# A change to a kernel

A Trainium2 kernel in raw Bass. Each change is traced through the code before it is run; then its result is given, and at the end why.

## The inputs

From the reference program:

~~~python
D_MODEL = 1024
BATCH = 1
SEQ = 512
DEPTH = 2
F32 = jnp.float32
GRID_W = 64
HEAD_DIM = 64
BRANCH_WIDTH = 256
N_BRANCHES = 4
LN_EPS = 1e-5
RMS_EPS = 1e-6
HY_WIDTH = 256
HY_ORDER = 2
HY_POS_EMB = 33
HY_FILT_HID = 64
HY_TARGET = 1e-2
HY_SHORT_DECAY_PCT = 0.3
HY_LONG_DECAY_PCT = 1.5
DIL_GROUPS = ((128, 1), (512, 4), (2048, 16))
DIL_N_GROUPS = 3
DIL_HEADS_PER_GROUP = 4
DIL_N_HEADS = DIL_N_GROUPS * DIL_HEADS_PER_GROUP
DIL_WIDTH = DIL_N_HEADS * HEAD_DIM
DIL_BLOCK = 128
S5_WIDTH = 256
S5_GROUP = 16
S5_N_GROUPS = S5_WIDTH // S5_GROUP
S5_STATE = 64
S5_DT_MIN = 1e-3
S5_DT_MAX = 1e-1
GQA_HEADS = 4
GQA_KV_HEADS = 2
GQA_WIDTH = GQA_HEADS * HEAD_DIM
GQA_KV_WIDTH = GQA_KV_HEADS * HEAD_DIM
GQA_BLOCK = 128
ROPE_THETA = 10000.0
IN_SPLITS = (3 * HY_WIDTH, 3 * DIL_WIDTH, S5_WIDTH, GQA_WIDTH, GQA_KV_WIDTH, GQA_KV_WIDTH, N_BRANCHES * D_MODEL)
N_IN = sum(IN_SPLITS)
N_EXPERTS = 16
EC_CAPACITY = 2
EXPERT_FF = 1024
DN_ALPHA = (2 * DEPTH) ** 0.25
~~~

The reference program's inputs, by name, type and shape:

~~~text
x: float32 [1, 512, 1024]
ln_in_g: float32 [1024]
ln_in_b: float32 [1024]
w_in: float32 [2, 1024, 7936]
hy_conv_w: float32 [2, 3, 768]
hy_conv_b: float32 [2, 768]
hy_w1: float32 [2, 33, 64]
hy_b1: float32 [2, 64]
hy_w2: float32 [2, 64, 64]
hy_b2: float32 [2, 64]
hy_w3: float32 [2, 64, 1024]
hy_freq: float32 [2, 2, 64]
hy_bias: float32 [2, 2, 256]
s5_lam_re: float32 [2, 2, 16, 64]
s5_lam_im: float32 [2, 2, 16, 64]
s5_log_dt: float32 [2, 2, 16]
s5_b_re: float32 [2, 2, 16, 64, 16]
s5_b_im: float32 [2, 2, 16, 64, 16]
s5_c_re: float32 [2, 2, 16, 16, 64]
s5_c_im: float32 [2, 2, 16, 16, 64]
s5_d: float32 [2, 256]
s5_glu_w: float32 [2, 256, 256]
s5_glu_b: float32 [2, 256]
gqa_q_norm: float32 [2, 64]
gqa_k_norm: float32 [2, 64]
w_branch: float32 [2, 4, 256, 1024]
w_out: float32 [2, 1024, 1024]
ln1_g: float32 [2, 1024]
ln1_b: float32 [2, 1024]
router_w: float32 [2, 1024, 16]
exp_w_gate: float32 [2, 16, 1024, 1024]
exp_w_up: float32 [2, 16, 1024, 1024]
exp_w_down: float32 [2, 16, 1024, 1024]
ln2_g: float32 [2, 1024]
ln2_b: float32 [2, 1024]
~~~

## The kernel

This version passes the check below. Parts that the changes do not touch are left out, as marked.

~~~python
import math
from contextlib import ExitStack
import numpy as np
import concourse.bass as bass
from concourse import mybir
F32 = mybir.dt.float32
F32R = mybir.dt.float32r
ALU = mybir.AluOpType
ACT = mybir.ActivationFunctionType
AX = mybir.AxisListType
P = 128
SEQ, DM, DEPTH = 512, 1024, 2
NT = SEQ // P
ND = DM // P
HD = 64
HYW, S5W = 256, 256
DILH, GROUPS, SLOTS = 12, 3, 4
# ... lines 18 to 20 left out
CW = 256
# ... lines 22 to 27 left out
FIRST_CHUNKS = [S50, GQ0, GK0, HY0, HY0 + 1, HY0 + 2]
SECOND_CHUNKS = list(range(DQ0, S50))
BRANCHES = [0, 2, 1, 3]
GATE_CHUNKS = [GATE0 + 4 * b + q for b in BRANCHES for q in range(4)]
RING = 4
SLOTS_E = 8
WB = 2
SPLIT_CHUNKS = SECOND_CHUNKS + GATE_CHUNKS
OUT_CHUNKS = DM // CW
N_FIRST, N_SECOND, N_GATE = len(FIRST_CHUNKS), len(SECOND_CHUNKS), len(GATE_CHUNKS)
PER_LAYER = N_FIRST + N_SECOND + N_GATE + OUT_CHUNKS
# ... lines 39 to 84 left out
        self.eng, self.sem, self.n = eng, sem, 0
# ... lines 86 to 108 left out
for _step, _i in FIRST_STEPS:
    UNIT_NAMES += {
        "mlp": [("mlp", _i)],
        "filter": [("filter", _i, 0), ("filter", _i, 1)],
        "norm": [("norm",)],
        "spectrum": [("spectrum", _i, 0), ("spectrum", _i, 1)],
        "nyquist": [("nyquist",)],
        "tokens": [("tokens", _i)],
        "forward": [("forward", _i, f) for f in range(NT)],
        "back": [("back", _i, c) for c in range(2)],
# ... lines 119 to 121 left out
SECOND_STEPS = [("split", 0), ("split", 1)] + [("halves", _c) for _c in range(ND)] + [("table", 8), ("rms", 0)]
# ... lines 123 to 132 left out
SECOND_STEPS += [("project", 8), ("output", 15), ("values", 8), ("split", 2 * N_SECOND), ("split", 2 * N_SECOND + 1), ("gelu", 0), ("glu", 0), ("glu", 1)]
HEADS = [g * SLOTS + s for s in range(SLOTS) for g in range(GROUPS)]
UNITS = []
for _n in range(DILH + GQH):
    UNITS += [(_n, None)] if _n < DILH and HEADS[_n] >= SLOTS else [(_n, _b) for _b in range(NT)]
N_UNITS = len(UNITS)
UNITS_BY = [sum(1 for _u in UNITS if _u[0] <= _n) for _n in range(DILH + GQH)]
N_DIL = UNITS_BY[DILH - 1]
GATE_UNITS = [_w for _w in range(2, N_DIL - 2) if _w % 3 != 0] + list(range(N_DIL + 1, N_UNITS, 2))
ATTEND_STEPS = []
for _w in range(N_UNITS + 2):
    if _w < N_UNITS:
        ATTEND_STEPS.append(("scores", _w))
    if _w < 2:
        ATTEND_STEPS += [("move", 2 * _w), ("move", 2 * _w + 1)]
    if _w in GATE_UNITS:
        _g = GATE_UNITS.index(_w)
        ATTEND_STEPS += [("gate", _g), ("split", _g + 2)]
    if 1 <= _w <= N_UNITS:
        ATTEND_STEPS.append(("turn", _w - 1))
    if _w >= 2:
        ATTEND_STEPS.append(("mix", _w - 2))
        _n = UNITS[_w - 2][0]
        if _n < DILH and _n % GROUPS == GROUPS - 1:
            ATTEND_STEPS.append(("combine", _n // GROUPS))
    if _w == N_DIL + 4:
        ATTEND_STEPS += [("features", (1, 0)), ("features", (1, 1))]
_gates = len(GATE_UNITS)
for _i in range(_gates, 2 * N_GATE):
# ... lines 162 to 167 stand in the diff
    g = {k: np.asarray(v) for k, v in inputs.items()}
    L = DEPTH
    d = {k: g[k] for k in ("ln_in_g", "ln_in_b", "w_in", "hy_w1", "hy_w2", "hy_w3", "w_branch", "w_out",
                           "ln1_g", "ln1_b", "router_w", "exp_w_gate", "exp_w_up", "exp_w_down", "ln2_g", "ln2_b")}
    d["x"] = g["x"][0]
    cols = lambda a: a.reshape(L, -1, P).transpose(0, 2, 1)
    d["hy_cols"] = np.stack([g["hy_freq"][:, 0], g["hy_freq"][:, 1], g["hy_b1"], g["hy_b2"]], -1)
    d["hy_conv"] = np.stack([cols(g["hy_conv_w"][:, 0]), cols(g["hy_conv_w"][:, 1]), cols(g["hy_conv_w"][:, 2]),
                             cols(g["hy_conv_b"])], -1)
    d["hy_bias_row"] = g["hy_bias"].reshape(L, 512)
    d["s5_dcol"] = cols(g["s5_d"])
    d["s5_glu_bcol"] = cols(g["s5_glu_b"])
    d["s5_glu_w"] = g["s5_glu_w"]
    tiles = lambda a: a.reshape(L, 2, 2, 4, P).transpose(0, 4, 2, 1, 3).reshape(L, P, S5_TILES)
    dt = np.repeat(g["s5_log_dt"][..., None], HD, axis=-1)
    d["s5_par"] = np.stack([tiles(g["s5_lam_re"]), tiles(g["s5_lam_im"]), tiles(dt)], 2).transpose(0, 1, 2, 3)
    bt = np.zeros((L, S5_TILES, P, 2, P), np.float32)
    ct = np.zeros((L, P, 2, S5_TILES, 32), np.float32)
    for part, (b, c) in enumerate(((g["s5_b_re"], g["s5_c_re"]), (g["s5_b_im"], g["s5_c_im"]))):
        for n in range(S5_TILES):
            jc, dr, jj = n // 8, n % 8 // 4, n % 4
# ... lines 189 to 195 left out
def build(nc, A, out, stage=99, depth=DEPTH):
    ctx = ExitStack()
    sems = []
    def sem(name):
        s = ctx.enter_context(nc.semaphore(name))
        sems.append(s)
        return s
    K = 1024
    class Area:
        def __init__(self, base, end):
            self.base, self.end = base, end
        def take(self, name, shape, dtype=F32):
            n = (4 * int(np.prod(shape[1:])) + 31) // 32 * 32
            a = nc.alloc_sbuf_tensor_at(name, shape, dtype, offset=FLOOR + self.base)
            self.base += n
            assert self.base <= self.end, (name, self.base, self.end)
            return a
    FLOOR = (nc.sbuf_base + 31) // 32 * 32
    END = 207 * K
    assert FLOOR + END <= nc.sbuf_usable_end
    m = Area(0, END)
    hT = m.take("hT", [P, ND, SEQ])
    ring = m.take("ring", [P, RING, ND, CW])
    ident = m.take("ident", [P, P])
    y_at = m.base
# ... lines 221 to 233 left out
    base = m.base
# ... lines 235 to 247 left out
    s5_end = m.base
# ... lines 249 to 254 left out
    z0_at = m.base
    z0 = m.take("z0", [P, NT, HYW])
    x1 = m.take("x1", [P, NT, HYW])
    share = m.base
    m = Area(z0_at, share)
# ... lines 260 to 262 left out
    m = Area(share, END)
# ... lines 264 to 274 left out
    m = Area(share, END)
# ... lines 276 to 278 left out
    prod = nc.alloc_sbuf_tensor_at("prod", [P, 4, NT, HYW], F32, offset=FLOOR + share)
    assert m.base <= END
    m = Area(s5_end, END - 8 * K)
# ... lines 282 to 285 left out
    kg = m.take("kg", [P, SEQ])
    attend_at = m.base
    gnorm = m.take("gnorm", [P, 6 * HD])
    rcos = m.take("rcos", [P, NT, HD])
    rsin = m.take("rsin", [P, NT, HD])
    gluw = m.take("gluw", [P, 2, S5W])
    glub = m.take("glub", [P, 2])
    ra_at = m.base
    ra = m.take("ra", [P, NT, 6 * HD])
    rb = m.take("rb", [P, NT, 6 * HD])
    vt = m.take("vt", [P, 2, SEQ])
    m = Area(ra_at, END - 8 * K)
    zg = m.take("zg", [P, 2, SEQ])
    zs = m.take("zs", [P, 2, SEQ])
    m = Area(0, 16 * K)
    h_lower = m.take("h_lower", [P, ND, SEQ], F32R)
    h_upper0 = Area(END - 8 * K, END).take("h_upper0", [P, ND // 2, SEQ], F32R)
    h_upper1 = Area(y_at + 8 * K, y_at + 16 * K).take("h_upper1", [P, ND // 2, SEQ], F32R)
    m = Area(16 * K, 48 * K)
    graw = m.take("graw", [P, 2, ND, CW])
    gsplit = m.take("gsplit", [P, 2, 2, ND, P], F32R)
# ... lines 307 to 313 stand in the diff
    m = Area(attend_at, END - 8 * K)
    pT = m.take("pT", [P, 2, SEQ])
    wb = m.take("wb", [P, WB, 2, CW])
    th = m.take("th", [P, 2, SEQ])
    term = m.take("term", [P, SEQ])
    yt = m.take("yt", [P, NT, 256])
    obuf = m.take("obuf", [P, 3, 4, HD])
    low = m.take("low", [P, 64])
    ssum = m.take("ssum", [P, 64])
# ... lines 323 to 328 stand in the diff
    accx = m.take("accx", [P, NT, DM])
    ering = [m.take(f"ering{i}", [P, 4, DM]) for i in range(6)]
    ering.append(nc.alloc_sbuf_tensor_at("ering6", [P, 4, DM], F32, offset=FLOOR))
    ering.append(nc.alloc_sbuf_tensor_at("ering7", [P, 4, DM], F32, offset=FLOOR + y_at))
    lng = m.take("lng", [P, DM])
    lnb = m.take("lnb", [P, DM])
    lnst = m.take("lnst", [P, NT, 12])
    lnmv = m.take("lnmv", [P, NT, 2])
    lnrs = m.take("lnrs", [P, NT])
    lnsh = m.take("lnsh", [P, NT])
    rmax = m.take("rmax", [P, NT])
    rw = m.take("rw", [P, ND, NE])
    m = Area(y_at, y_at + 16 * K)
    affT = m.take("affT", [NE, SEQ])
    work = m.take("work", [NE, SEQ])
    gt = m.take("gt", [NE, SEQ])
    eq = m.take("eq", [NE, SEQ])
    top8 = m.take("top8", [NE, 8])
    left = m.take("left", [NE, 1])
    m = Area(16 * K, 48 * K)
    xs = m.take("xs", [P, ND, P])
# ... lines 350 to 357 left out
    acc = ctx.enter_context(nc.psum_tensor("acc", [P, 2, 512], F32))
    pair = ctx.enter_context(nc.psum_tensor("pair", [P, 2, 512], F32))
# ... lines 360 to 362 left out
    acc_full, acc_free = sem("acc_full"), sem("acc_free")
# ... lines 364 to 381 left out
    glu_in = sem("glu_in")
    rms_sum = sem("rms_sum")
    rms_root = sem("rms_root")
    rope_done = sem("rope_done")
    heads_full = sem("heads_full")
    heads_free = sem("heads_free")
    glu_z = sem("glu_z")
    glu_full = sem("glu_full")
    glu_gate = sem("glu_gate")
    glu_out = sem("glu_out")
    low_done = sem("low_done")
    exp_done = sem("exp_done")
    turn_full = sem("turn_full")
    turn_out = sem("turn_out")
    mix_full = sem("mix_full")
    score_full = sem("score_full")
    comb_arg = sem("comb_arg")
    comb_exp = sem("comb_exp")
    gate_out = sem("gate_out")
    side_full = sem("side_full")
    side_free = sem("side_free")
# ... lines 403 to 408 stand in the diff
             self.stored) = self.all = [sem(name + n) for n in ("_loaded", "_var", "_root", "_scale", "_normed",
                                                                "_product", "_out", "_full", "_free", "_stored")]
    norm_1, norm_2 = Norm("norm_1"), Norm("norm_2")
    dve_link5 = sem("dve_link5")
    x_in = sem("x_in")
    consts = sem("consts")
    rw_in = sem("rw_in")
    route_full = sem("route_full")
    route_arg = sem("route_arg")
    route_exp = sem("route_exp")
    route_soft = sem("route_soft")
    route_turned = sem("route_turned")
    aff_out = sem("aff_out")
    pos_ready = sem("pos_ready")
    pos_turned = sem("pos_turned")
    pos_out = sem("pos_out")
    slots_in = sem("slots_in")
    gather_full = sem("gather_full")
    xs_out = sem("xs_out")
    pgT_full = sem("pgT_full")
    pgT_out = sem("pgT_out")
    spread_full = sem("spread_full")
    spread_free = sem("spread_free")
    hid_out = sem("hid_out")
    silu_out = sem("silu_out")
    oute_out = sem("oute_out")
    hidT_full = sem("hidT_full")
    hidT_out = sem("hidT_out")
    chosen = sem("chosen")
    b_in = [sem(f"b_in{i}") for i in range(2)]
    far_in = [sem(f"far_in{i}") for i in range(2)]
# ... lines 440 to 449 stand in the diff
                                                    spread_free, hid_out, silu_out, oute_out, hidT_full, hidT_out, chosen]
    C = A["const"]
    def chunk_arrived(eng, n):
        eng.wait_ge(ring_in[n % RING], 16 * (n // RING + 1))
    def b_load(sp, l, n):
        if n >= 2:
            sp.wait_ge(bu_full, n - 1)
        sp.dma_start(bT[:, n % 2], A["s5_b"][l, n]).then_inc(b_in[n % 2], 16)
    def ring_loads(sp, l, first, count):
        for n in range(first, first + count):
            if n >= RING:
                sp.wait_ge(acc_full, 2 * (n - RING + 1))
            src = A["w_in"][l].rearrange("(c p) n -> p c n", p=P)[:, :, FIRST_CHUNKS[n] * CW:(FIRST_CHUNKS[n] + 1) * CW]
            sp.dma_start(ring[:, n % RING], src).then_inc(ring_in[n % RING], 16)
    def raw_load(sp, l, m):
        if m < 2:
            last = max(n for n in range(N_FIRST) if n % RING == m)
            sp.wait_ge(acc_full, 2 * last + 2)
        else:
            sp.wait_ge(split_low, 2 * (m - 2) + 2)
        c = SPLIT_CHUNKS[m]
        src = A["w_in"][l].rearrange("(c p) n -> p c n", p=P)[:, :, c * CW:(c + 1) * CW]
        sp.dma_start(graw[:, m % 2], src).then_inc(graw_in[m % 2], 16)
    def raw_half(g):
        return graw[:, g // 2 % 2, :, g % 2 * P:(g % 2 + 1) * P]
    def split_upper(act, g):
        act.wait_ge(graw_in[g // 2 % 2], 16 * (g // 4 + 1))
        if g >= 2:
            act.wait_ge(acc_full, 2 * N_FIRST + g - 1)
        act.activation(gsplit[:, g % 2, 0], raw_half(g), ACT.Copy).then_inc(split_up, 1)
    def split_lower(eng, g):
        eng.wait_ge(split_up, g + 1)
        eng.tensor_tensor(gsplit[:, g % 2, 1], raw_half(g), gsplit[:, g % 2, 0], ALU.subtract).then_inc(split_low, 1)
    def three_passes(pe, out_, a, b, first, last):
        pe.matmul(out_, a[0], b[0], start=first, stop=False)
        pe.matmul(out_, a[0], b[1], start=False, stop=False)
        return pe.matmul(out_, a[1], b[0], start=False, stop=last)
    def split_features(pe, g, uppers):
        for c in range(ND):
            if g == 0:
                pe.wait_ge(halves_low, c + 1)
            w = [gsplit[:, g % 2, part, c, :] for part in range(2)]
# ... lines 492 to 504 stand in the diff
                           start=(c == 0), stop=(c == ND - 1))
        return mm
    def project_tokens(pe, n, j):
        for q in range(2):
            t = 2 * j + q
            for c in range(ND):
                mm = pe.matmul(acc[:, j, q * CW:(q + 1) * CW], hT[:, c, t * P:(t + 1) * P],
                               ring[:, n % RING, c, :], start=(c == 0), stop=(c == ND - 1))
        return mm
    def project(pe, n, by_tokens):
        chunk_arrived(pe, n)
        for j in range(2):
            if n >= 1:
                pe.wait_ge(acc_free, 2 * (n - 1) + j + 1)
            mm = (project_tokens if by_tokens else project_features)(pe, n, j)
            mm.then_inc(acc_full, 1)
    def apart(a):
        return a.rearrange("p (m t) -> p t m", t=NT)
    def s5_inputs(pe, n):
        jc, d = n // 8, n % 8 // 4
# ... lines 525 to 540 left out
    def s5_turns(act, n):
        if n >= 1:
            act.wait_ge(tabled, n)
        act.activation(turn[:, :], iota[:, :], ACT.Copy, scale=par[:, 7, n:n + 1]).then_inc(turned, 1)
# ... lines 545 to 551 left out
    def s5_fractions(dve, n, link):
# ... lines 553 to 555 left out
        link(dve.tensor_scalar(frac[:, :], turn[:, :], ROUND, ROUND, ALU.add, ALU.subtract))
        dve.tensor_tensor(frac[:, :], turn[:, :], frac[:, :], ALU.subtract).then_inc(fracted, 1)
    def s5_scan(dve, n, link):
# ... lines 559 to 566 left out
        link(dve.tensor_tensor(rot[:, 0, 1], rot[:, 0, 1], rot[:, 1, 0], ALU.subtract))
# ... lines 568 to 576 left out
        dve.tensor_tensor(xx[:, 0], rot[:, 0, 0], rot[:, 1, 1], ALU.subtract)
# ... lines 578 to 598 left out
    def first_programs(l, block):
# ... lines 600 to 635 left out
        def _(act):
# ... lines 637 to 645 left out
            for step, i in FIRST_STEPS:
                if step == "project":
                    for j in range(2):
                        act.wait_ge(acc_full, 2 * i + j + 1)
                        if i == 0:
                            ins = act.activation(uT[:, j, :], acc[:, j, :], ACT.Copy)
                        elif i <= 2:
                            ins = act.activation(gtok[:, 2 * j:2 * j + 2, (i - 1) * CW:i * CW],
                                                 acc[:, j, :].rearrange("p (q n) -> p q n", q=2), ACT.Copy)
                        else:
# ... lines 656 to 658 left out
                            ins = act.activation(hyT[:, 2 * (i - 3) + j, 1:SEQ + 1], acc[:, j, :], ACT.Copy)
# ... lines 660 to 678 left out
                elif step == "spectrum":
                    act.wait_ge(kre_raw, i + 1)
                    link(act.activation(kre[:, i, :], kre[:, i, :], ACT.Copy, scale=wf[:, i:i + 1]))
                    if i == 3:
                        act.sem_inc(kre_ready, 1)
                elif step == "tokens":
                    bank = unit_full(act, ("tokens", i))
                    dst = (z0, x1)[i // 2][:, 2 * (i % 2):2 * (i % 2) + 2, :]
                    ins = act.activation(dst, bank.rearrange("p (q n) -> p q n", q=2), ACT.Copy)
                    unit_read(act, link, ins, ("tokens", i))
                    act.sem_inc(tokens_out, 1)
                elif step == "forward":
                    for f in range(NT):
# ... lines 692 to 694 left out
                        ins = act.activation(spec[:, f, :, :], bank.rearrange("p (q n) -> p q n", q=2), ACT.Copy)
# ... lines 696 to 698 left out
        def _(dve):
# ... lines 700 to 707 left out
            link(dve.tensor_scalar(pr(8), pr(7), ROUND, ROUND, ALU.add, ALU.subtract))
            link(dve.tensor_tensor(pr(7), pr(7), pr(8), ALU.subtract))
# ... lines 710 to 727 left out
            link(dve.tensor_tensor(pr(15), pr(15), pr(9), ALU.subtract))
# ... lines 729 to 738 left out
            link.mark(dve.tensor_tensor(cr, r4[0], r4[1], ALU.subtract))
            link(dve.scalar_tensor_tensor(ci, r4[2], -1.0, r4[3], ALU.mult, ALU.subtract))
            for step, i in FIRST_STEPS:
# ... lines 742 to 748 left out
                elif step == "mlp":
# ... lines 750 to 754 left out
                    link(dve.tensor_scalar(sq[0:HD, 1, :], sq[0:HD, 0, :], ROUND, ROUND, ALU.add, ALU.subtract))
                    dve.tensor_tensor(sq[0:HD, 1, :], sq[0:HD, 0, :], sq[0:HD, 1, :], ALU.subtract).then_inc(mlp_arg, 1)
                elif step == "filter":
# ... lines 758 to 768 left out
                    link(dve.tensor_tensor(fb[:, i, :], fa[:, i, :], bwd[:, :], ALU.subtract))
# ... lines 770 to 819 left out
                elif step == "product":
# ... lines 821 to 832 left out
                    link.mark(dve.tensor_tensor(prod[:, 0], prod[:, 0], prod[:, 1], ALU.subtract))
# ... lines 834 to 933 left out
    def second_block(l):
        with nc.Block() as block:
            @block.sync
            def _(sp):
# ... lines 938 to 942 left out
                for m in range(2, N_SECOND + 2):
# ... lines 944 to 947 left out
            def _(pool):
                for g in range(2 * N_SECOND + 2):
# ... lines 950 to 955 left out
            def _(act):
                link = Link(act, act_link2)
                for step, i in SECOND_STEPS:
                    if step == "project":
                        for j in range(2):
                            act.wait_ge(acc_full, 2 * (N_FIRST + i) + j + 1)
                            c = i
                            if c < 3:
# ... lines 964 to 966 left out
                                link.mark(act.activation(tiles(qd[0:HD, 2 * (2 * c + j), :]), apart(acc[0:HD, j, :]), ACT.Copy, scale=-(HD ** -0.5)))
                                ins = act.activation(tiles(qd[HD:P, 2 * (2 * c + j) + 1, :]), apart(acc[HD:P, j, :]), ACT.Copy, scale=-(HD ** -0.5))
                            elif c == 3:
                                ins = act.activation(kd[:, j, :], acc[:, j, :], ACT.Copy)
                            elif c < 6:
                                ins = act.activation(kd[:, 2 * (c - 3) + j, :].rearrange("p (t m) -> p t m", t=NT), apart(acc[:, j, :]), ACT.Copy)
                            else:
                                if c > 6:
                                    act.wait_ge(values_full, 2 * (c - 7) + j + 1)
                                ins = act.activation(vt[:, j, :], acc[:, j, :], ACT.Copy)
                            ins.then_inc(acc_free, 1)
                            if 2 * i + j + 2 < 2 * N_SECOND:
                                split_upper(act, 2 * i + j + 2)
                    elif step == "halves":
                        act.activation((h_upper0, h_upper1)[i // 4][:, i % 4, :], hT[:, i, :], ACT.Copy).then_inc(halves_up, 1)
# ... lines 982 to 989 left out
                    elif step == "heads":
# ... lines 991 to 993 left out
                        if i < 2:
                            link.mark(act.activation(qg[0:HD, i, :], misc[0:HD, i % 2, :], ACT.Copy, scale=-(HD ** -0.5)))
                            ins = act.activation(qg[HD:P, i + 2, :], misc[HD:P, i % 2, :], ACT.Copy, scale=-(HD ** -0.5))
                        else:
                            ins = act.activation(kg[:, :], misc[:, i % 2, :], ACT.Copy)
                        ins.then_inc(heads_free, 1)
                    elif step == "values":
                        for j in range(2):
                            act.wait_ge(values_full, 2 * (i - 6) + j + 1)
                            at = (i - 6) * CW + j * P
                            act.activation(vd[:, :, at:at + P], misc[:, j, :].rearrange("p (t n) -> p t n", t=NT), ACT.Copy).then_inc(values_out, 1)
# ... lines 1005 to 1014 left out
            def _(dve):
                link = Link(dve, dve_link2)
                for step, i in SECOND_STEPS:
# ... lines 1018 to 1024 left out
                    elif step == "halves":
                        dve.wait_ge(halves_up, i + 1)
                        dve.tensor_tensor(h_lower[:, i, :], hT[:, i, :], (h_upper0, h_upper1)[i // 4][:, i % 4, :], ALU.subtract).then_inc(halves_low, 1)
# ... lines 1028 to 1065 left out
            def _(pe):
                for step, i in SECOND_STEPS:
                    if step == "project":
                        for g in (2 * i, 2 * i + 1):
                            pe.wait_ge(split_low, g + 1)
                            pe.wait_ge(acc_free, 2 * N_FIRST + g - 1)
                            split_features(pe, g, (h_upper0, h_upper1)).then_inc(acc_full, 1)
# ... lines 1073 to 1084 left out
                    elif step == "values":
                        pe.wait_ge(acc_free, 2 * (N_FIRST + i) + 2)
# ... lines 1087 to 1103 left out
    def attend_block(l):
        with nc.Block() as block:
            @block.sync
            def _(sp):
                def gate_loads(n):
                    if n >= 2:
                        raw_load(sp, l, N_SECOND + n)
                    if n >= WB:
                        sp.wait_ge(side_full, SIDE[("gate", 2 * (n - WB) + 1)] + 1)
                    br, c = BRANCHES[n // 4], n % 4
                    src = A["w_branch"][l, br].rearrange("(k p) n -> p k n", p=P)[:, :, c * CW:(c + 1) * CW]
                    sp.dma_start(wb[:, n % WB], src).then_inc(wb_in[n % WB], 16)
                def far_load(n):
                    if n >= 2:
                        sp.wait_ge(low_done, UNITS_BY[n - 2])
                    sp.dma_start(far[:, n % 2, :], C["c_far"][HEADS[n]]).then_inc(far_in[n % 2], 16)
                far_load(0)
                for n in range(WB):
                    gate_loads(n)
                far_load(1)
                for step, i in ATTEND_STEPS:
                    if step == "scores":
                        n = UNITS[i][0]
                        if i + 1 == UNITS_BY[n] and n + 2 < DILH:
# ... lines 1128 to 1135 stand in the diff
                    if step == "scores":
                        act.wait_ge(low_done, i + 1)
                        if i >= 2:
                            act.wait_ge(turn_full, i - 1)
                        n, b = UNITS[i]
                        src = sm if n < DILH else pair
                        if b is None:
                            for t in range(NT):
                                keys = slice(t * P, (t + 1) * P)
                                ins = act.activation(pr[:, i % 2, keys], src[:, i % 2, keys], ACT.Exp, scale=-1.0,
                                                     bias=low[:, 4 * n + t:4 * n + t + 1], accum_out=ssum[:, 4 * n + t:4 * n + t + 1])
                        else:
                            at = slice(4 * n + b, 4 * n + b + 1)
# ... lines 1149 to 1154 stand in the diff
                        split_upper(act, 2 * N_SECOND + i)
                    elif step == "turn":
                        act.wait_ge(turn_full, i + 1)
                        if i >= 2:
                            act.wait_ge(mix_full, i - 1)
                        act.activation(pT[:, i % 2, :], ys[:, i % 2, :], ACT.Copy).then_inc(turn_out, 1)
                    elif step == "combine":
                        act.wait_ge(comb_arg, i + 1)
                        act.activation(ew[:, :], ew[:, :], ACT.Exp).then_inc(comb_exp, 1)
                    elif step == "gate":
                        n, j = N_FIRST + N_SECOND + i // 2, i % 2
                        act.wait_ge(acc_full, 2 * n + j + 1)
                        if i >= 2:
                            act.wait_ge(gate_out, i - 1)
                        act.activation(th[:, j, :], acc[:, j, :], ACT.Tanh, scale=0.5).then_inc(acc_free, 1)
            @block.vector
            def _(dve):
                link = Link(dve, dve_link3)
                for step, i in ATTEND_STEPS:
                    if step == "scores":
                        n, b = UNITS[i]
                        dve.wait_ge(score_full, i + 1)
                        if n < DILH:
                            dve.wait_ge(far_in[n % 2], 16 * (n // 2 + 1))
                            if i >= 2:
                                dve.wait_ge(exp_done, i - 1)
                            if b is None:
                                v = sm[:, i % 2, :].rearrange("p (t m) -> p t m", t=NT)
                                link(dve.tensor_tensor(v, pair[:, i % 2, :].rearrange("p (t m) -> p t m", t=NT),
                                                       far[:, n % 2, 0:P].unsqueeze(1).to_broadcast([P, NT, P]), ALU.add))
                                dve.tensor_reduce(low[:, 4 * n:4 * n + 4], v, AX.X, ALU.min).then_inc(low_done, 1)
                            else:
                                dve.tensor_tensor_reduce(out=sm[:, i % 2, :], in0=pair[:, i % 2, :],
                                                         in1=far[:, n % 2, NT - 1 - b:NT - 1 - b + SEQ], scale=1.0, scalar=3e38,
# ... lines 1189 to 1194 stand in the diff
                        n = UNITS[i][0]
                        dve.wait_ge(mix_full, i + 1)
                        own = HD * (HEADS[n] % 2 if n < DILH else (n - DILH) // 2)
                        bank = misc[:, 0, :].rearrange("p (b d) -> p b d", d=P)[:, :, own:own + HD]
                        if n < DILH:
                            link(dve.tensor_copy(obuf[:, n % 3], bank))
                        else:
                            h = n - DILH
                            dve.wait_ge(exp_done, i + 1)
                            link(dve.reciprocal(rs[:, :], ssum[:, 4 * n:4 * n + 4]))
                            link(dve.tensor_tensor(yt[:, :, h * HD:(h + 1) * HD], bank, rs[:, :].unsqueeze(2).to_broadcast([P, 4, HD]), ALU.mult))
                        dve.sem_inc(o_free, 1)
                    elif step == "combine":
                        lo = low[:, 12 * i:12 * i + 12]
                        dve.wait_ge(exp_done, UNITS_BY[GROUPS * i + GROUPS - 1])
                        link(dve.tensor_tensor(rs[:, :], lo[:, 0:4], lo[:, 4:8], ALU.min))
                        link(dve.tensor_tensor(rs[:, :], rs[:, :], lo[:, 8:12], ALU.min))
                        v3 = lambda a: a.rearrange("p (g b) -> p g b", g=3)
                        link(dve.tensor_tensor(v3(ew[:, :]), rs[:, :].unsqueeze(1).to_broadcast([P, 3, 4]), v3(lo), ALU.subtract))
                        dve.sem_inc(comb_arg, 1)
# ... lines 1215 to 1234 left out
                    elif step == "gate":
                        br, d = i // 8, i % 8
                        dve.wait_ge(acc_free, 2 * (N_FIRST + N_SECOND) + i + 1)
                        dve.wait_ge(side_full, SIDE[("gate", i)] + 1)
                        if br == 0:
                            link(dve.scalar_tensor_tensor(merged[:, d, :], th[:, i % 2, :], 1.0, misc[:, 1, :], ALU.add, ALU.mult))
                            dve.sem_inc(side_free, 1)
                        else:
                            link(dve.scalar_tensor_tensor(term[:, :], th[:, i % 2, :], 1.0, misc[:, 1, :], ALU.add, ALU.mult))
                            dve.sem_inc(side_free, 1)
                            link(dve.tensor_tensor(merged[:, d, :], merged[:, d, :], term[:, :], ALU.add))
                        if br == 3:
                            link(dve.tensor_scalar(merged[:, d, :], merged[:, d, :], 0.5, None, ALU.mult))
                        dve.sem_inc(gate_out, 1)
            @block.tensor
            def _(pe):
                for step, i in ATTEND_STEPS:
# ... lines 1252 to 1275 left out
                    elif step == "mix":
# ... lines 1277 to 1290 left out
                        mm.then_inc(mix_full, 1)
# ... lines 1292 to 1300 left out
                    elif step == "gate":
                        n, j = N_FIRST + N_SECOND + i // 2, i % 2
                        g = 2 * N_SECOND + i
                        pe.wait_ge(split_low, g + 1)
                        if i == 0:
                            pe.wait_ge(moved, 4)
                        pe.wait_ge(acc_free, 2 * N_FIRST + g - 1)
                        split_features(pe, g, (h_upper0, h_upper1_moved)).then_inc(acc_full, 1)
                        br = BRANCHES[i // 8]
                        if j == 0:
                            pe.wait_ge(wb_in[i // 2 % WB], 16 * (i // 2 // WB + 1))
                        if SIDE[("gate", i)] >= 1:
                            pe.wait_ge(side_free, SIDE[("gate", i)])
                        for k in range(2):
                            mm = pe.matmul(misc[:, 1, :], wb[:, i // 2 % WB, k, j * P:(j + 1) * P], yT[br][:, k, :], start=(k == 0), stop=(k == 1))
# ... lines 1316 to 1346 left out
    def norm_scalar(act, z, x, lag):
        for stage_, t in norm_order([("root", 0), ("apply", 0), ("copy", lag)]):
# ... lines 1349 to 1354 left out
            else:
                for s in range(2):
                    act.wait_ge(z.full, 2 * t + s + 1)
                    act.activation(hT[:, 4 * s:4 * s + 4, t * P:(t + 1) * P], misc[:, s, :].rearrange("p (c n) -> p c n", c=4),
                                   ACT.Copy).then_inc(z.free, 1)
# ... lines 1360 to 1381 left out
    def expert_load(sp, l, i, u):
        w, q, half = USES[u]
        k, n = slot(i, u)
        if n >= 2:
            sp.wait_ge(slot_used[k], n - 1)
        src = A[w][l, 2 * i + q].rearrange("(c p) n -> p c n", p=P)[:, 4 * half:4 * half + 4, :]
        sp.dma_start(ering[k][:, :, :], src).then_inc(slot_in[k], 16)
    def start_block():
        z = norm_1
        with nc.Block() as block:
            @block.sync
            def _(sp):
                for t in range(NT):
                    sp.dma_start(h[:, t, :], A["x"][t * P:(t + 1) * P, :]).then_inc(rows_in[t], 16)
# ... lines 1396 to 1402 left out
                pool.memset(half_pi[:, :], math.pi / 2)
                pool.memset(eps_ln[:, :], LN_EPS).then_inc(consts, 1)
                pool.memset(eps_rms[:, :], RMS_EPS)
                norm_pool(pool, z)
            @block.scalar
            def _(act):
                act.wait_ge(consts, 1)
                norm_scalar(act, z, h, 1)
            @block.vector
            def _(dve):
                norm_vector(dve, Link(dve, dve_link4), z, h, 1, lambda t, s: dve.wait_ge(rows_in[t], 16))
            @block.tensor
            def _(pe):
                pe.wait_ge(x_in, 32)
                for t in range(NT):
                    turn_tile(pe, z, t)
    def finish_block(l):
        z = norm_1
        with nc.Block() as block:
            @block.sync
            def _(sp):
# ... lines 1424 to 1430 stand in the diff
            @block.gpsimd
            def _(pool):
                norm_pool(pool, z)
            @block.scalar
            def _(act):
                norm_scalar(act, z, h, 1)
                act.wait_ge(route_arg, 1)
                act.activation(aff[:, :, :], aff[:, :, :], ACT.Exp).then_inc(route_exp, 1)
                act.wait_ge(route_turned, 1)
                act.activation(affT[:, :], pair[0:NE, 1, :], ACT.Copy).then_inc(aff_out, 1)
                for t in range(NT):
                    act.activation(accx[:, t, :], h[:, t, :], ACT.Copy, scale=ALPHA)
                act.wait_ge(pos_turned, 1)
                act.activation(posT[:, :, :], pair[:, 0, 0:NT * NE].rearrange("p (t e) -> p t e", e=NE), ACT.Copy).then_inc(pos_out, 1)
            @block.vector
            def _(dve):
                link = Link(dve, dve_link4)
                def residual(t, s):
                    u = 2 * (N_FIRST + N_SECOND + N_GATE) + 2 * t + s
                    if t == 0 and s == 0:
                        dve.wait_ge(x_in, 16)
                    dve.wait_ge(acc_full, u + 1)
                    hs = h[:, t, s * 512:(s + 1) * 512]
                    link(dve.scalar_tensor_tensor(hs, hs, ALPHA, acc[:, s, :], ALU.mult, ALU.add))
# ... lines 1455 to 1459 left out
                link(dve.tensor_tensor(aff[:, :, :], lg, rmax[:, :].unsqueeze(2).to_broadcast([P, NT, NE]), ALU.subtract))
                dve.sem_inc(route_arg, 1)
                dve.wait_ge(route_exp, 1)
                link(dve.tensor_reduce(rmax[:, :], aff[:, :, :], AX.X, ALU.add))
                link(dve.reciprocal(rmax[:, :], rmax[:, :]))
                link(dve.tensor_tensor(aff[:, :, :], aff[:, :, :], rmax[:, :].unsqueeze(2).to_broadcast([P, NT, NE]), ALU.mult))
                dve.sem_inc(route_soft, 1)
                dve.wait_ge(aff_out, 1)
                for r in range(CAP // 8):
                    src = affT if r == 0 else work
                    link(dve.max(top8[:, :], src[:, :]))
                    if r < CAP // 8 - 1:
                        link(dve.match_replace(work[:, :], top8[:, :], src[:, :], -1.0))
                kth = top8[:, 7:8]
                every = wide(ones[0:NE, 0:1], SEQ)
                link.mark(dve.tensor_scalar(gt[:, :], affT[:, :], kth, None, ALU.is_gt))
                link(dve.tensor_scalar(eq[:, :], affT[:, :], kth, None, ALU.is_equal))
                link.mark(dve.tensor_reduce(left[:, :], gt[:, :], AX.X, ALU.add))
                link(dve.tensor_tensor_scan(work[:, :], every, eq[:, :], 0.0, ALU.mult, ALU.add))
                link(dve.tensor_scalar(left[:, :], left[:, :], -1.0, float(CAP), ALU.mult, ALU.add))
                link(dve.scalar_tensor_tensor(eq[:, :], work[:, :], left[:, 0:1], eq[:, :], ALU.is_le, ALU.mult))
                link(dve.tensor_tensor(gt[:, :], gt[:, :], eq[:, :], ALU.add))
                link(dve.tensor_tensor_scan(work[:, :], every, gt[:, :], 0.0, ALU.mult, ALU.add))
# ... lines 1483 to 1498 stand in the diff
                    for k in range(ND):
                        mm = pe.matmul(pair[:, 0, t * NE:(t + 1) * NE], hT[:, k, t * P:(t + 1) * P], rw[:, k, :], start=(k == 0), stop=(k == ND - 1))
                    return mm
                out_tile(0)
                out_tile(1)
                turn_tile(pe, z, 0)
                out_tile(2)
                pe.wait_ge(rw_in, 16)
                route_tile(0)
                turn_tile(pe, z, 1)
                out_tile(3)
                route_tile(1)
                turn_tile(pe, z, 2)
                route_tile(2)
                turn_tile(pe, z, 3)
                mm = route_tile(3)
                mm.then_inc(route_full, 1)
                pe.wait_ge(route_soft, 1)
                for t in range(NT):
                    mm = pe.transpose(pair[0:NE, 1, t * P:(t + 1) * P], aff[:, t, :], ident[:, :])
# ... lines 1519 to 1523 left out
    def experts_block(l):
        z = norm_2
        PAIRS = NE // 2
        with nc.Block() as block:
            @block.sync
            def _(sp):
                norm_loads(sp, z, A["ln2_g"][l], A["ln2_b"][l])
                sp.dma_start(slots[:, :], C["c_iota"][:, 1:CAP + 1]).then_inc(slots_in, 16)
                for i in range(PAIRS):
                    for u in range(7 if i == 0 else 0, len(USES)):
                        expert_load(sp, l, i, u)
# ... lines 1535 to 1542 left out
            def _(act):
                for i in range(PAIRS):
                    act.wait_ge(gather_full, i + 1)
                    act.activation(xs[:, :, :], misc[:, :, :].rearrange("p b (c n) -> p (b c) n", n=P), ACT.Copy).then_inc(xs_out, 1)
# ... lines 1547 to 1549 left out
                    act.activation(pgT[:, i % 2, :], misc[:, 0, :], ACT.Copy).then_inc(pgT_out, 1)
                    for q in range(2):
# ... lines 1552 to 1555 left out
                        act.activation(sg[:, :], acc[:, 0, :], ACT.Silu).then_inc(silu_out, 1)
# ... lines 1557 to 1559 left out
                        act.activation(hidT[:, q, :], misc[:, q, :], ACT.Copy).then_inc(hidT_out, 1)
# ... lines 1561 to 1563 left out
                    act.activation(oute[:, :], ys[:, :, :].rearrange("p a n -> p (a n)"), ACT.Copy).then_inc(oute_out, 1)
                norm_scalar(act, z, accx, 2)
            @block.vector
            def _(dve):
# ... lines 1568 to 1588 left out
                for i in range(PAIRS):
                    if i + 1 < PAIRS:
                        choose(i + 1)
                    for q in range(2):
# ... lines 1593 to 1596 left out
                        dve.tensor_tensor(hid[:, :], sg[:, :], acc[:, 1, :], ALU.mult).then_inc(hid_out, 1)
# ... lines 1598 to 1606 left out
            def _(pe):
                def gather(i):
# ... lines 1609 to 1611 left out
                    for c in range(ND):
# ... lines 1613 to 1620 left out
                def hidden(i, q):
# ... lines 1622 to 1624 left out
                    for part in range(2):
                        for half in range(2):
# ... lines 1627 to 1629 left out
                            for c in range(4):
                                for n in range(2):
                                    mm = pe.matmul(acc[CAP * n:CAP * n + CAP, part, :], xs[:, 4 * half + c, q * CAP:(q + 1) * CAP],
# ... lines 1633 to 1693 left out
    clear_block(norm_1.all + [consts, x_in, dve_link4] + rows_in)
# ... lines 1695 to 1721 left out
~~~

## The check

Each version is built for the chip and then run in the instruction-level simulator with its race detector on. The run must end, and the outputs must be finite and agree with the reference within bounds. A version can fail by a data race, a semaphore race, a deadlock, NaN or inf, wrong values, a read of memory that it has not written, or a refusal by the build. The simulator fills memory that was never written with NaN and refuses most reads of bytes that still belong to an earlier tile.

## Change 1, to the kernel above

~~~diff
--- before.py
+++ after.py
@@ -162,6 +162,10 @@
     if _i == 24:
         ATTEND_STEPS += [("features", (3, 0)), ("features", (3, 1))]
     ATTEND_STEPS += [("gate", _i)] + ([("split", _i + 2)] if _i + 2 < 2 * N_GATE else [])
+    if 26 <= _i < 26 + OUT_CHUNKS:
+        ATTEND_STEPS += [("w_out", _i - 26)]
+    if _i >= 2 * N_GATE - 2:
+        ATTEND_STEPS += [("merged", 4 * (_i % 2) + _d) for _d in range(4)]
 SIDE = {s: n for n, s in enumerate(x for x in ATTEND_STEPS if x[0] in ("gate", "features"))}
 assert len(SIDE) == 36
 def lay_out(inputs):
@@ -307,7 +311,9 @@
     m = Area(base + 8 * K, base + 16 * K)
     h_upper1_moved = m.take("h_upper1_moved", [P, ND // 2, SEQ], F32R)
     m = Area(base + 16 * K, s5_end)
+    merged_at = m.base
     merged = m.take("merged", [P, ND, SEQ])
+    far_at = m.base
     far = m.take("far", [P, 2, FARW])
     sm = m.take("sm", [P, 2, SEQ])
     pr = m.take("pr", [P, 2, SEQ])
@@ -323,6 +329,13 @@
     ew = m.take("ew", [P, 12])
     es = m.take("es", [P, 12])
     rs = m.take("rs", [P, 4])
+    m = Area(s5_end, attend_at)
+    wo_raw = m.take("wo_raw", [P, OUT_CHUNKS, ND, CW])
+    wo_lower = nc.alloc_sbuf_tensor_at("wo_lower", [P, OUT_CHUNKS, ND, CW], F32R, offset=FLOOR + s5_end)
+    wo_upper = [m.take(f"wo_upper{c}", [P, ND, CW], F32R) for c in range(OUT_CHUNKS - 1)]
+    wo_upper.append(Area(far_at, far_at + 8 * K).take("wo_upper_last", [P, ND, CW], F32R))
+    merged_lower = nc.alloc_sbuf_tensor_at("merged_lower", [P, ND, SEQ], F32R, offset=FLOOR + merged_at)
+    merged_upper = Area(16 * K, 32 * K).take("merged_upper", [P, ND, SEQ], F32R)
     m = Area(base, END)
     h = m.take("h", [P, NT, DM])
     assert m.base == base + 16 * K
@@ -403,6 +416,7 @@
     yt_ready = sem("yt_ready")
     o_free = sem("o_free")
     rows_in = [sem(f"rows_in{t}") for t in range(NT)]
+    wo_in = rows_in
     class Norm:
         def __init__(self, name):
             (self.loaded, self.var, self.root, self.scale, self.normed, self.product, self.out, self.full, self.free,
@@ -440,10 +454,10 @@
     wb_in = [sem(f"wb_in{i}") for i in range(WB)]
     graw_in = [sem(f"graw_in{i}") for i in range(2)]
     moved = sem("moved")
+    out_up, out_low, merged_up, merged_low = (sem(n) for n in ("out_up", "out_low", "merged_up", "merged_low"))
     values_full, values_out = sem("values_full"), sem("values_out")
     halves_up, halves_low = sem("halves_up"), sem("halves_low")
     split_up, split_low = sem("split_up"), sem("split_low")
-    wo_in = [sem(f"wo_in{i}") for i in range(OUT_CHUNKS)]
     slot_in = [sem(f"slot_in{i}") for i in range(SLOTS_E)]
     slot_used = [sem(f"slot_used{i}") for i in range(SLOTS_E)]
     late_sems = norm_2.all + slot_in + slot_used + [dve_link5, slots_in, gather_full, xs_out, pgT_full, pgT_out, spread_full,
@@ -492,13 +506,9 @@
             mm = three_passes(pe, acc[:, g % 2, :], w, (uppers[c // 4][:, c % 4, :], h_lower[:, c, :]), c == 0, c == ND - 1)
         return mm
     def out_load(sp, l, c):
-        if c < 2:
-            slot_last = max(m for m in range(len(SPLIT_CHUNKS)) if m % 2 == c)
-            sp.wait_ge(split_low, 2 * slot_last + 2)
-        else:
-            sp.wait_ge(acc_full, 2 * (N_FIRST + N_SECOND + N_GATE) - 3 + c)
+        sp.wait_ge(mix_full, N_UNITS)
         src = A["w_out"][l].rearrange("(c p) n -> p c n", p=P)[:, :, c * CW:(c + 1) * CW]
-        sp.dma_start(ring[:, c], src).then_inc(wo_in[c], 16)
+        sp.dma_start(wo_raw[:, c], src).then_inc(wo_in[c], 16)
     def project_features(pe, n, j):
         for c in range(ND):
             mm = pe.matmul(acc[:, j, :], ring[:, n % RING, c, j * P:(j + 1) * P], hT[:, c, :],
@@ -1128,8 +1138,9 @@
                             far_load(n + 2)
                     elif step == "gate" and i % 2 and i // 2 + WB < N_GATE:
                         gate_loads(i // 2 + WB)
-                for c in range(OUT_CHUNKS):
-                    out_load(sp, l, c)
+                    elif step == "gate" and i // 2 + WB == N_GATE:
+                        for c in range(OUT_CHUNKS):
+                            out_load(sp, l, c)
             @block.scalar
             def _(act):
                 for step, i in ATTEND_STEPS:
@@ -1149,6 +1160,14 @@
                             ins = act.activation(pr[:, i % 2, :], src[:, i % 2, :], ACT.Exp, scale=-1.0, bias=low[:, at],
                                                  accum_out=ssum[:, at])
                         ins.then_inc(exp_done, 1)
+                    elif step == "w_out":
+                        act.wait_ge(wo_in[i], 16)
+                        if i == 0:
+                            act.wait_ge(mix_full, N_UNITS)
+                        act.activation(wo_upper[i][:, :, :], wo_raw[:, i], ACT.Copy).then_inc(out_up, 1)
+                    elif step == "merged":
+                        act.wait_ge(gate_out, 2 * N_GATE - ND + i + 1)
+                        act.activation(merged_upper[:, i, :], merged[:, i, :], ACT.Copy).then_inc(merged_up, 1)
                     elif step == "move":
                         act.activation(h_upper1_moved[:, i, :], h_upper1[:, i, :], ACT.Copy).then_inc(moved, 1)
                     elif step == "split":
@@ -1189,6 +1208,12 @@
                                                          op0=ALU.add, op1=ALU.min, accum_out=low[:, 4 * n + b:4 * n + b + 1]).then_inc(low_done, 1)
                         else:
                             dve.tensor_reduce(low[:, 4 * n + b:4 * n + b + 1], pair[:, i % 2, :], AX.X, ALU.min).then_inc(low_done, 1)
+                    elif step == "w_out":
+                        dve.wait_ge(out_up, i + 1)
+                        dve.tensor_tensor(wo_lower[:, i], wo_raw[:, i], wo_upper[i][:, :, :], ALU.subtract).then_inc(out_low, 1)
+                    elif step == "merged":
+                        dve.wait_ge(merged_up, i + 1)
+                        dve.tensor_tensor(merged_lower[:, i, :], merged[:, i, :], merged_upper[:, i, :], ALU.subtract).then_inc(merged_low, 1)
                     elif step == "split":
                         split_lower(dve, 2 * N_SECOND + i)
                     elif step == "mix" and i + 1 == UNITS_BY[UNITS[i][0]]:
@@ -1424,7 +1449,9 @@
                 sp.dma_start(h[:, :, :], out.rearrange("(t p) n -> p t n", p=P)).then_inc(x_in, 16)
                 norm_loads(sp, z, A["ln1_g"][l], A["ln1_b"][l])
                 sp.dma_start(rw[:, :, :], A["router_w"][l].rearrange("(c p) e -> p c e", p=P)).then_inc(rw_in, 16)
-                for u in range(6):
+                expert_load(sp, l, 0, 5)
+                sp.wait_ge(acc_full, 2 * (N_FIRST + N_SECOND + N_GATE + OUT_CHUNKS))
+                for u in range(5):
                     expert_load(sp, l, 0, u)
                 sp.wait_ge(route_full, 1)
                 expert_load(sp, l, 0, 6)
@@ -1483,16 +1510,17 @@
                 dve.tensor_tensor(work[:, :], work[:, :], gt[:, :], ALU.mult).then_inc(pos_ready, 1)
             @block.tensor
             def _(pe):
+                pe.wait_ge(out_low, OUT_CHUNKS)
+                pe.wait_ge(merged_low, ND)
                 def out_tile(t):
                     for s in range(2):
                         pe.wait_ge(acc_free, 2 * (N_FIRST + N_SECOND + N_GATE) + 2 * t + s - 1)
                         for q in range(2):
                             c = 2 * s + q
-                            if t == 0:
-                                pe.wait_ge(wo_in[c], 16)
                             for k in range(ND):
-                                mm = pe.matmul(acc[:, s, q * CW:(q + 1) * CW], merged[:, k, t * P:(t + 1) * P],
-                                               ring[:, c, k, :], start=(k == 0), stop=(k == ND - 1))
+                                x = (merged_upper[:, k, t * P:(t + 1) * P], merged_lower[:, k, t * P:(t + 1) * P])
+                                w = (wo_upper[c][:, k, :], wo_lower[:, c, k, :])
+                                mm = three_passes(pe, acc[:, s, q * CW:(q + 1) * CW], x, w, k == 0, k == ND - 1)
                         mm.then_inc(acc_full, 1)
                 def route_tile(t):
                     pe.wait_ge(z.free, 2 * t + 2)
~~~

### Trace

1. Hunks in order.
   - ATTEND_STEPS gains `("w_out", 0..3)` after gates 26..29 and `("merged", 0..7)` after gates 30 and 31.
   - New buffers: `wo_raw`, `wo_lower` (same bytes as `wo_raw`), `wo_upper[0..3]`, `merged_lower` (same bytes as `merged`), and `merged_upper` at 16K..32K.
   - `wo_in` becomes an alias of `rows_in`.
   - Four semaphores are added: `out_up, out_low, merged_up, merged_low`.
   - `out_load` waits on `mix_full` and fills `wo_raw`.
   - On sync, the `out_load` loop moves from after the step loop to inside it.
   - Scalar and vector gain the split steps.
   - Expert loads in `finish_block` are reordered around an `acc_full` wait.
   - The output matmuls become three passes over upper and lower parts.

2. Sizes. `wo_raw` is 4*8*256*4 = 32 KiB, and three `wo_upper` take 24 KiB, 56 KiB in all between `s5_end` and `attend_at`. The printed uses suggest qd 24, kd 12, vd 12, qg 8 and kg 2 KiB there, which is 58 KiB; the allocations of the first four are left out. The last `wo_upper` is 8 KiB at `far_at`. Slices such as `far[..., NT-1-b : NT-1-b+SEQ]` need at least 515 columns, so far and sm together hold at least 2*515*4 + 4096 = 8216 bytes. It therefore covers far and part of sm, and does not reach `pr`. No space refusal shows.

3. Are far, sm and the attention operands dead when overwritten? `sp.wait_ge(mix_full, N_UNITS)` with N_UNITS = 24 + 16 = 40 means every mix has finished. A mix follows its turn, exp and score reduction through `turn_out`, `exp_done` and `low_done`. Scalar reaches far/sm only after `act.wait_ge(wo_in[i], 16)`, and for i == 0 also waits on `mix_full` itself. The old readers are ordered.

4. Operand legality. Scalar writes F32R from F32 with Copy, and vector subtracts F32R from F32 into F32R, the forms `split_upper` and `split_lower` already have. The in-place subtract has equal input and output addresses element by element. The matmul takes stationary [128,128] and moving [128,256], with output 256 columns of one bank. In each bank, group q=0 is complete when q=1's start flag clears the bits, so only bits are lost and not data, as the Trainium skill's PSUM page states.

5. Sync's new branch, by hand. The code is `elif step == "gate" and i % 2 and i // 2 + WB < N_GATE: gate_loads(...)`, then `elif step == "gate" and i // 2 + WB == N_GATE: for c in range(OUT_CHUNKS): out_load(sp, l, c)`. Here WB = 2 and N_GATE = 16.
   - i = 1: odd, 0+2 < 16, so `gate_loads(2)`.
   - i = 26: even, 13+2 = 15, neither branch.
   - i = 27: odd, 15 < 16, so `gate_loads(15)`.
   - i = 28: first branch fails (even); second has 14+2 == 16, so four `out_load`s.
   - i = 29: first branch fails (16 < 16 is false); second again has 14+2 == 16, so four more `out_load`s.
   - i = 30, 31: 15+2 = 17, neither.

   The second condition has no parity test, so every chunk is loaded twice.

6. Does anything hold the second set back? The only wait in `out_load` is `mix_full >= 40`, already met. Between i = 28 and i = 29 on sync stand only `split` and `w_out` entries, for which sync has no code. Eight DMAs go out back to back; DMA 0 and DMA 4 both write `wo_raw[:, 0]`, and both increment `wo_in[0]`, reaching 32. The DMA page of the Trainium skill says that DMAs on one issuing queue are not ordered in completion, and that a semaphore wait is what orders them. Two unordered writes to the same bytes result.

7. Readers of those bytes. Scalar passes `wo_in[0] >= 16` and reads `wo_raw[:, 0]`; vector then writes `wo_lower[:, 0]` over the same bytes. DMA 4 may land before, during or after. Landing after the subtract puts the raw weight back where the lower part should be, and the tensor engine would add upper*raw again. Nobody waits for 32. The 16 can also be met by a mixture of both DMAs' engine completions, so the semaphore is unsound too.

8. A separate question: is graw dead when `merged_upper` is written? `merged_upper[:, 0..3]` covers 16K..24K, which is `graw[:, 0]`. The last split, index 31, has g = 18+31 = 49 and reads graw[:, 24%2 = 0], second half, on vector. Scalar's merged 0 comes after its gate 30, whose waits give `gate_out >= 29` (vector's gate 28) and `acc_full`. The tensor engine's gate 30 waited for `split_low >= 49`, meaning g = 48 only. The merged step's own wait, 32-8+0+1 = 25, is weaker. Vector's order is gate 28, split 30, gate 29, split 31, so split 31 is not implied. This is a second unordered write against a read, though timing usually leaves room. Merged 4..7 follows gate 31, which needs `split_low >= 50`, and is safe.

9. `wo_in = rows_in`: after start, the printed `clear_block(... + rows_in)` resets it, so layer 0 begins at 0. The per-layer clears are in left-out lines, so layer 1 cannot be settled here.

10. The wait cycle. Scalar's w_out 0 (after gate 26) needs the sync load reached at i = 28, after `gate_loads(15)`. That waits for `split_low >= 46` (g = 45, split 27) and `side_full` of gate 25, since n-WB = 13 gives gate 2*13+1 = 27. Correction: it is gate 27's side product that is needed.

11. Does that close a cycle? Gate 27's features need split 27 (g = 45, `split_low >= 46`), issued by scalar and vector after gate 25, before w_out 0, and `acc_free >= 12+45-1 = 56`, scalar's gate 25. Its side product needs vector's gate 26, whose Tanh precedes w_out 0 on scalar. Gate 27 therefore completes on the tensor engine while scalar waits at w_out 0, and there is no deadlock.

12. In `finish_block`, the tensor engine waits for `out_low >= 4` and `merged_low >= 8`, both supplied in full. The expert loads into slots 0..4 now wait for all output tiles; slot 5's early load depends on addresses in left-out lines.

13. Weighing: the duplicated loads of step 5 happen on every schedule, and the two unordered writes to `wo_raw` arise as soon as the second set is issued. The graw overlap is the same kind of fault, somewhat later. The shared `wo_in` count is a semaphore fault met alongside, and wrong values would only follow. The forecast is a data race on `wo_raw`.

Verdict before the run: it fails with a data race (chance of passing: 4 in 100).

### Result

The version failed with a data race.

~~~text
RaceCondition: Single-core race (core 0)
WRITE(wo_raw_142) without proper synchronization with prior op WRITE(wo_raw_142) that updates rows_in0 to 16, but this WRITE only waited on rows_in0 >= 0 since its last clear or decrement (16 increments before that are not counted). Both are SDMA packets (numbered per (queue, engine) ring, over the whole run, in the order their producers registered them): prior is packets on HWDGE queue of SP (qSPDynamicHW) engines 0,1,2,3,4,5,6,7,8,9,10,11,12,13,14,15 (#107 on engine 0); current is packets on HWDGE queue of SP (qSPDynamicHW) engines 0,1,2,3,4,5,6,7,8,9,10,11,12,13,14,15 (#111 on engine 0): sa [cut]
Prior Instruction I-3180 :  SP DMACopy wait:S[mix_full]>=40 out=[dt.float32@wo_raw_142_set:[[8192, 128], [256, 8], [1, 256]], R64[SP_bcreg0_lo:SP_bcreg0_hi]] in=[dt.float32@in_w_out_dram_set:R[SP_tmp_2980][[1024, 128], [131072, 8], [1, 256]], R64[SP_bcreg0_lo:SP_bcreg0_hi]] queue=qSPDynamicHW mode=Copy oob_is_err=True cce_op=AluOpType.bypass single_packet=False ant_dge_precooked=True  update:S[rows_in0]+=16
Current Instruction I-3188 :  SP DMACopy wait:S[mix_full]>=40 out=[dt.float32@wo_raw_142_set:[[8192, 128], [256, 8], [1, 256]], R64[SP_bcreg0_lo:SP_bcreg0_hi]] in=[dt.float32@in_w_out_dram_set:R[SP_tmp_2980][[1024, 128], [131072, 8], [1, 256]], R64[SP_bcreg0_lo:SP_bcreg0_hi]] queue=qSPDynamicHW mode=Copy oob_is_err=True cce_op=AluOpType.bypass single_packet=False ant_dge_precooked=True  update:S[rows_in0]+=16
~~~

## Trying a fix

Steps 5 and 6 found it: I-3180 and I-3188 are the `wo_raw[:, 0]` loads of i = 28 and i = 29, both waiting only for `mix_full` >= 40. One parity test is missing. Step 8's `graw` overlap needs `split_low` >= 50 before `merged_upper` is written.

~~~diff
--- before.py
+++ after.py
@@ -1139,5 +1139,5 @@
                     elif step == "gate" and i % 2 and i // 2 + WB < N_GATE:
                         gate_loads(i // 2 + WB)
-                    elif step == "gate" and i // 2 + WB == N_GATE:
+                    elif step == "gate" and i % 2 == 0 and i // 2 + WB == N_GATE:
                         for c in range(OUT_CHUNKS):
                             out_load(sp, l, c)
@@ -1168,4 +1168,5 @@
                     elif step == "merged":
                         act.wait_ge(gate_out, 2 * N_GATE - ND + i + 1)
+                        act.wait_ge(split_low, 2 * len(SPLIT_CHUNKS))
                         act.activation(merged_upper[:, i, :], merged[:, i, :], ACT.Copy).then_inc(merged_up, 1)
                     elif step == "move":
~~~

Only i = 28 now issues the four loads, so each `wo_in` counts one DMA. The added wait is for 2 * 25 = 50, reached by vector's split 31, which needs only scalar steps before merged 0, so no cycle closes. What remains open is layer 1: the clearing of `rows_in` and slot 5's address rest on left-out lines, likely sound. Chance of passing: 85 in 100.

The patched version passed the check.

The pass confirms that one set of loads ends the reported race. The patch, not run on a chip, cures it and keeps the change; the `split_low` wait was not run alone. Scalar gives up writing `merged_upper` ahead of split 31. The forecast's "needs only scalar steps" is false: vector's gate 29 comes first and waits on the tensor engine's `side_full`. Its conclusion holds, since that product waits for no scalar step from merged 0 on. Layer 1 and slot 5 were guesses.

## Why change 1 failed

By the Trainium skill's DMA page, sharing a queue does not order a second DMA's write after the first's write; a wait on the first DMA's completion semaphore does, and nothing here waited on it between the two. Before the change the loop stood after the steps and ran once; chunk 0 also waited for `split_low` 50, guarding the first `graw` slot's bytes.

A chip can be harmed: a second load landing after the subtract restores the raw weight where `wo_lower` belongs (not run).

The trace in hindsight. The forecast was right. Steps 5 and 6 decided it: the branch is taken at 28 and 29, and the two loads are the pair that the message reports.

Step 10's "`side_full` of gate 25" is false: `SIDE[("gate", 2 * (n - WB) + 1)]` with n = 15 is gate 27, as the step itself corrects.

The second fault, step 8, stands on printed lines: gate 30 needs `split_low` 49, while split 31 reads the first `graw` slot on vector and raises it to 50. The patched version waits for 2 * 25 = 50 before each merged step, so it lacks this fault; no message reported it. Steps 2, 9 and 12 rested partly on left-out lines.

To carry over. When a block of loads moves from after a loop into a branch inside it, count by hand for how many loop values the condition holds, above all where it divides an index by two. Each repeat writes the same bytes again, and the queue alone does not order that write after the first.
